# Splitting the final sample-output store into per-quarter transfers over the SP and ACT queues

A Trainium2 kernel in raw Bass, reviewed for correctness before it was run.

## The reference

~~~python
import jax, jax.numpy as jnp
from jax import lax
import numpy as np
D_MODEL = 1024
BATCH = 1
SEQ = 256
DEPTH = 1
DEC_BATCH = 8
DEC_SEQ = 4
PAST_LEN = 2048
PAGE_SIZE = 128
D_MIX = D_MODEL
D_CONV = D_MIX // 2
D_POOL = D_MIX - D_CONV
CONV_HEADS = 8
CONV_W = 3
POOL_WINDOWS = (2, 4, 8, 16)
N_POOL_GROUPS = len(POOL_WINDOWS)
POOL_GROUP = D_POOL // N_POOL_GROUPS
POOL_BUF = max(POOL_WINDOWS) - 1
D_IN = 3 * D_CONV + D_POOL
N_EXPERTS = 32
TOP_K = 4
D_FF = D_MODEL
SWIGLU_LIMIT = 7.0
SWIGLU_ALPHA = 1.702
EPS = 1e-5
kernel_name = "hymba_conv_pool_moe_step"
def rmsnorm(x, g):
    xf = x.astype(jnp.float32)
    y = xf * lax.rsqrt(jnp.mean(xf * xf, axis=-1, keepdims=True) + EPS)
    return (y * g.astype(jnp.float32)).astype(x.dtype)
def conv_mixer(pc, buf, conv_w):
    b_gate = pc[..., :D_CONV]
    c_gate = pc[..., D_CONV:2 * D_CONV]
    h = pc[..., 2 * D_CONV:]
    u = c_gate * h
    s = u.shape[1]
    up = jnp.concatenate([buf.astype(u.dtype), u], axis=1)
    y = up[:, 0:s] * conv_w[0]
    for k in range(1, CONV_W):
        y = y + up[:, k:k + s] * conv_w[k]
    return b_gate * y, up[:, -(CONV_W - 1):]
def pool_mixer(v, buf, start_pos, pool_w, pool_scale):
    s = v.shape[1]
    vp = jnp.concatenate([buf.astype(v.dtype), v], axis=1)
    vf = vp.astype(jnp.float32)
    cs = jnp.concatenate([jnp.zeros_like(vf[:, :1]), jnp.cumsum(vf, axis=1)], axis=1)
    hi = cs[:, POOL_BUF + 1:POOL_BUF + 1 + s]
    pos = (start_pos + jnp.arange(s, dtype=jnp.int32)).astype(jnp.float32)
    vfx = v.astype(jnp.float32)
    outs = []
    for g, w in enumerate(POOL_WINDOWS):
        sl = slice(g * POOL_GROUP, (g + 1) * POOL_GROUP)
        lo = cs[:, POOL_BUF + 1 - w:POOL_BUF + 1 - w + s, sl]
        cnt = jnp.minimum(jnp.float32(w), pos + 1.0)[None, :, None]
        outs.append((hi[..., sl] - lo) / cnt - vfx[..., sl])
    p = jnp.stack(outs, axis=2).astype(v.dtype)
    z = jnp.einsum('bsgc,gcd->bsgd', p, pool_w).reshape(v.shape)
    return z * pool_scale, vp[:, -POOL_BUF:]
def moe(x, router_w, router_b, w1, b1, w2, b2):
    shp = x.shape
    xt = x.reshape(-1, shp[-1])
    logits = xt.astype(jnp.float32) @ router_w.astype(jnp.float32) + router_b.astype(jnp.float32)
    vals, idx = lax.top_k(logits, TOP_K)
    gates = jax.nn.softmax(vals, axis=-1)
    combine = jnp.sum(jax.nn.one_hot(idx, N_EXPERTS, dtype=jnp.float32) * gates[..., None], axis=1)
    combine = combine.astype(x.dtype)
    acc = jnp.zeros_like(xt)
    for e in range(N_EXPERTS):
        gu = xt @ w1[e] + b1[e]
        gate = jnp.minimum(gu[:, :D_FF], SWIGLU_LIMIT)
        lin = jnp.clip(gu[:, D_FF:], -SWIGLU_LIMIT, SWIGLU_LIMIT)
        glu = gate * jax.nn.sigmoid(SWIGLU_ALPHA * gate)
        out = (glu * (lin + 1.0)) @ w2[e] + b2[e]
        acc = acc + combine[:, e:e + 1] * out
    return acc.reshape(shp)
def layer(x, conv_buf, pool_buf, start_pos, l, norm_mix_g, w_in, conv_w, pool_w, pool_scale,
          w_out, norm_ffn_g, router_w, router_b, exp_w1, exp_b1, exp_w2, exp_b2):
    xn = rmsnorm(x, norm_mix_g[l])
    proj = jnp.einsum('bsd,de->bse', xn, w_in[l])
    zc, new_conv = conv_mixer(proj[..., :3 * D_CONV], conv_buf, conv_w[l])
    zp, new_pool = pool_mixer(proj[..., 3 * D_CONV:], pool_buf, start_pos, pool_w[l], pool_scale[l])
    z = jnp.concatenate([zc, zp], axis=-1)
    x = x + jnp.einsum('bse,ed->bsd', z, w_out[l])
    x = x + moe(rmsnorm(x, norm_ffn_g[l]), router_w[l], router_b[l],
                exp_w1[l], exp_b1[l], exp_w2[l], exp_b2[l])
    return x, new_conv, new_pool
def setup_inputs(seed: int = 0) -> dict:
    key = jax.random.key(seed)
    ks = jax.random.split(key, 20)
    f = jnp.float32
    n = lambda k, s, sc: jax.random.normal(k, s, f) * sc
    return {
        "x_prompt": n(ks[0], (BATCH, SEQ, D_MODEL), 1.0),
        "x_sample": n(ks[1], (DEC_BATCH, DEC_SEQ, D_MODEL), 1.0),
        "state_conv": n(ks[2], (DEPTH, DEC_BATCH, CONV_W - 1, D_CONV), 1.0),
        "state_pool": n(ks[3], (DEPTH, DEC_BATCH, POOL_BUF, D_POOL), 1.0),
        "norm_mix_g": 1.0 + n(ks[4], (DEPTH, D_MODEL), 0.01),
        "w_in": n(ks[5], (DEPTH, D_MODEL, D_IN), D_MODEL ** -0.5),
        "conv_w": n(ks[6], (DEPTH, CONV_W, D_CONV), CONV_W ** -0.5),
        "pool_w": n(ks[7], (DEPTH, N_POOL_GROUPS, POOL_GROUP, POOL_GROUP), POOL_GROUP ** -0.5),
        "pool_scale": 1.0 + n(ks[8], (DEPTH, D_POOL), 0.1),
        "w_out": n(ks[9], (DEPTH, D_MIX, D_MODEL), D_MIX ** -0.5),
        "norm_ffn_g": 1.0 + n(ks[10], (DEPTH, D_MODEL), 0.01),
        "router_w": n(ks[11], (DEPTH, D_MODEL, N_EXPERTS), D_MODEL ** -0.5),
        "router_b": n(ks[12], (DEPTH, N_EXPERTS), 0.01),
        "exp_w1": n(ks[13], (DEPTH, N_EXPERTS, D_MODEL, 2 * D_FF), D_MODEL ** -0.5),
        "exp_b1": n(ks[14], (DEPTH, N_EXPERTS, 2 * D_FF), 0.01),
        "exp_w2": n(ks[15], (DEPTH, N_EXPERTS, D_FF, D_MODEL), D_FF ** -0.5),
        "exp_b2": n(ks[16], (DEPTH, N_EXPERTS, D_MODEL), 0.01),
        "final_norm_g": 1.0 + n(ks[17], (D_MODEL,), 0.01),
    }
def reference(x_prompt, x_sample, state_conv, state_pool, norm_mix_g, w_in, conv_w, pool_w,
              pool_scale, w_out, norm_ffn_g, router_w, router_b, exp_w1, exp_b1, exp_w2,
              exp_b2, final_norm_g):
    params = (norm_mix_g, w_in, conv_w, pool_w, pool_scale, w_out, norm_ffn_g,
              router_w, router_b, exp_w1, exp_b1, exp_w2, exp_b2)
    hp = x_prompt
    hs = x_sample
    cp_list, pp_list, cs_list, ps_list = [], [], [], []
    for l in range(DEPTH):
        zero_conv = jnp.zeros((x_prompt.shape[0], CONV_W - 1, D_CONV), x_prompt.dtype)
        zero_pool = jnp.zeros((x_prompt.shape[0], POOL_BUF, D_POOL), x_prompt.dtype)
        hp, ncp, npp = layer(hp, zero_conv, zero_pool, 0, l, *params)
        hs, ncs, nps = layer(hs, state_conv[l], state_pool[l], PAST_LEN, l, *params)
        cp_list.append(ncp); pp_list.append(npp)
        cs_list.append(ncs); ps_list.append(nps)
    y_prompt = rmsnorm(hp, final_norm_g)
    y_sample = rmsnorm(hs, final_norm_g)
    new_conv_prompt = jnp.stack(cp_list, axis=0)
    new_pool_prompt = jnp.stack(pp_list, axis=0)
    new_conv_sample = jnp.stack(cs_list, axis=0)
    new_pool_sample = jnp.stack(ps_list, axis=0)
    return (y_prompt, y_sample, new_conv_prompt, new_pool_prompt, new_conv_sample, new_pool_sample)
_drawn_inputs = setup_inputs
def setup_inputs(seed=0):
    import zlib
    import numpy as np
    out = dict(_drawn_inputs(seed))
    spreads = {}
    factors = {'router_b': 2.938, 'exp_b1': 8.0, 'exp_b2': 8.0, 'final_norm_g': 5.725}
    for name, (base, spread) in spreads.items():
        noise = np.random.default_rng([zlib.crc32(name.encode()), seed]).standard_normal(out[name].shape)
        drawn = base * np.exp(spread * noise) if base else spread * noise
        out[name] = __import__('jax').numpy.asarray(drawn.astype(out[name].dtype))
    for name, factor in factors.items():
        out[name] = (out[name] * factor).astype(out[name].dtype)
    return out
~~~

## The kernel before

This version passed the check below.

Parts that the change does not touch are left out, as marked.

~~~python
from contextlib import ExitStack
import concourse.bass as bass
from concourse import mybir
F32 = mybir.dt.float32
F32R = mybir.dt.float32r
BF16 = mybir.dt.bfloat16
I32 = mybir.dt.int32
U32 = mybir.dt.uint32
ALU = mybir.AluOpType
ACT = mybir.ActivationFunctionType
AX = mybir.AxisListType
P = 128
BANK = 512
SWIGLU_LIMIT = 7.0
SWIGLU_ALPHA = 1.702
EPS = 1e-5
TOP_K = 4
FILLERS = (3.0e38, 2.9e38, 2.8e38, 2.7e38)
WINDOWS = (2, 4, 8, 16)
SLOTS = 64
UNITS = 4
CHUNK = 4096
# ... lines 23 to 30 left out
def hybrid_moe_layer(nc, x_prompt, x_sample, state_conv, state_pool, norm_mix_g, w_in, conv_w,
                     pool_w, pool_scale, w_out, norm_ffn_g, router_w, router_b, exp_w1, exp_b1,
                     exp_w2, exp_b2, final_norm_g, y_prompt, y_sample, new_conv_prompt,
                     new_pool_prompt, new_conv_sample, new_pool_sample):
    _, NP, D = x_prompt.shape
    NB, NT, _ = x_sample.shape
    NS = NB * NT
    T = NP + NS
    DC, DPL = state_conv.shape[3], state_pool.shape[3]
    CB, PB = state_conv.shape[2], state_pool.shape[2]
    E = router_w.shape[2]
    F = exp_w2.shape[2]
    KD = D // P
    KC = DC // P
    NTILE = (T + P - 1) // P
    rows = [min(P, T - P * t) for t in range(NTILE)]
    NG = len(WINDOWS)
    PAIRS = E // 2
    HALF = PAIRS // 2
    ROUNDS = (T + SLOTS - 1) // SLOTS
    W1N = 2 * F // BANK
    YN = D // BANK
    assert NP == 2 * P and NS == 32 and D == F and DC == DPL and KC == NG and D % BANK == 0
    CL = CB + NP + NB * (CB + NT)
    PL = PB + NP + NB * (PB + NT)
    CS, PS = CB + NP, PB + NP
    CY = CL - CB
    ctx = ExitStack()
    with ctx:
        def sb(name, shape, dt=F32):
            return ctx.enter_context(nc.sbuf_tensor(name, shape, dt))
        def sem(name):
            return ctx.enter_context(nc.semaphore(name))
# ... lines 64 to 89 left out
        pick_logits = sb("pick_logits", [P, E + 1])
        ident = sb("ident", [P, P])
        before = sb("before", [P, P], F32R)
        ones = sb("ones", [P, P], F32R)
        place = nc.alloc_sbuf_tensor_at("place", [P, NTILE, 2, SLOTS], BF16, offset=nc.sbuf_base - 4 * 2 * P)
        slot_id = sb("slot_id", [P, SLOTS])
        vecs = sb("vecs", [P, 5 * KD])
        router_g = sb("router_g", [P, KD, E])
        bias_e = sb("bias_e", [P, E])
        fix = sb("fix", [P, NG, 16])
        ramp = sb("ramp", [P, 16])
        warm = sb("warm", [P, 1])
        sumsq = sb("sumsq", [P, 3, NTILE])
        sumsq_right = sb("sumsq_right", [P, NTILE])
        rms = sb("rms", [P, 3, NTILE])
        half = sb("half", [P, NTILE])
        logits = sb("logits", [P, NTILE, E + TOP_K])
        top8 = sb("top8", [P, NTILE, 4 * TOP_K])
        mask = sb("mask", [P, NTILE + 1, E], F32R)
        combine = sb("combine", [P, NTILE, E + 2])
        rank = sb("rank", [P, NTILE, E + 2])
        denom = sb("denom", [P, NTILE])
        most = sb("most", [P, 1])
        more_f = sb("more_f", [P, 1])
        more_i = sb("more_i", [P, 1], I32)
        psum = ctx.enter_context(nc.psum_tensor("psum", [P, 8, BANK], F32))
        flat_ring = ring[:].rearrange("p u e n -> p (u e n)")
        w_in_sb = flat_ring[:, 0:back_half].rearrange("p (j k n) -> p j k n", j=4, k=KD)
        w2_flat = flat_ring[:, back_half:2 * back_half]
        ring_w1 = ring[:].rearrange("p u a (j n) -> p u (a j) n", j=2)
        ring_flat = ring[:].rearrange("p u a n -> p u (a n)")
        ring_w2 = ring[:].rearrange("p u e (j n) -> p u e j n", j=4)
        w_out_sb = w2_flat[:, 0:KD * D].rearrange("p (k n) -> p k n", k=KD)
        at = KD * D
        def scratch(blocks, length):
            nonlocal at
            v = w2_flat[:, at:at + blocks * length].rearrange("p (k n) -> p k n", k=blocks)
            at += blocks * length
            return v
        u_pad = scratch(KC, CL)
        v_pad = scratch(NG, PL)
        sum_a = scratch(NG, PL)
        sum_b = scratch(NG, PL)
        conv_at = at
        conv_y = scratch(KC, CL)
        assert at <= back_half and KC * CL >= D
        flat_router = router_g[:].rearrange("p k e -> p (k e)")
        QUARTER = D // 4
        samples_acc = flat_router[:, 0:QUARTER]
        assert KD * E == QUARTER and 4 * NS == P and E == NS
        flat_rows = rows_all[:].rearrange("p a n -> p (a n)")
        flat_work = flat_rows[:, 7 * D:15 * D]
        gain_final = held[:, 0, 0:D]
        gain_samples = held[:, 0, D:D + QUARTER]
        others_at = 5 * D - NTILE * (2 * E + TOP_K)
        others = flat_work[:, others_at:others_at + NTILE * (E + TOP_K)].rearrange("p (t e) -> p t e", t=NTILE)
        shifted = flat_work[:, 5 * D - NTILE * E:5 * D].rearrange("p (t e) -> p t e", t=NTILE)
        flat_h = flat_work[:, 0:3 * D]
        flat_r = flat_work[:, 3 * D:6 * D]
        logit_parts = flat_r[:, 0:T]
        x_raw = flat_rows[:, 0:KD * T].rearrange("p (k n) -> p k n", k=KD)
        first_at = KD * T
        x_first = flat_rows[:, first_at:first_at + NTILE * D].rearrange("p (t n) -> p t n", t=NTILE)
        pooled_at = first_at + KC * T
        c_gate = flat_rows[:, first_at:pooled_at].rearrange("p (k n) -> p k n", k=KC)
        p_t = flat_rows[:, pooled_at:pooled_at + NG * PL].rearrange("p (k n) -> p k n", k=NG)
        assert first_at + NTILE * D <= 6 * D and pooled_at + NG * PL <= 6 * D
        rms_b = gain[:, 0:T]
        rms_sq = gain[:, T:2 * T]
        diag = gain[:, 2 * T:2 * T + NTILE * P].rearrange("p (t n) -> p t n", t=NTILE)
        x1_at = KD * D + CHUNK
        assert KC * CL + NG * 2 * T <= CHUNK
        x1_t = w2_flat[:, x1_at:x1_at + KD * T].rearrange("p (k n) -> p k n", k=KD)
        x1_sq_first = flat_rows[:, first_at + 2 * KC * T:first_at + 3 * KC * T].rearrange("p (k n) -> p k n", k=KC)
        x1_sq_rest = flat_work[:, 3 * D:3 * D + (KD - KC) * T].rearrange("p (k n) -> p k n", k=KD - KC)
        assert first_at + 3 * KC * T <= 6 * D
        assert x1_at + KD * T <= back_half - D
        x_parts = nc.alloc_sbuf_tensor_at("x_parts", [P, 2, KD, T], F32R, offset=work_at)
        w_high = nc.alloc_sbuf_tensor_at("w_high", [P, 3, DC], F32R, offset=work_at + 4 * 2 * KD * T)
        assert 2 * KD * T + 3 * DC <= 2 * 3 * D
        w_high_back = nc.alloc_sbuf_tensor_at("w_high_back", [P, DC], F32R, offset=back_at)
        w_high_place = nc.alloc_sbuf_tensor_at("w_high_place", [P, DC], F32R, offset=samples_thirds_at)
        before_made = nc.alloc_sbuf_tensor_at("before_made", [P, P], F32, offset=pick_b2_at)
        w_low = nc.alloc_sbuf_tensor_at("w_low", [P, 4, KD, DC], F32R, offset=ring_at)
        w_out_low = nc.alloc_sbuf_tensor_at("w_out_low", [P, KD, D], F32R, offset=ring_at + 4 * back_half)
        z_pool_parts = nc.alloc_sbuf_tensor_at("z_pool_parts", [P, NG, 2 * T], F32R, offset=ring_at + 4 * (back_half + KD * D + KC * CL))
        bias_parts = nc.alloc_sbuf_tensor_at("bias_parts", [P, 3, BANK], F32R, offset=bias_at)
        extra = flat_work[:, 6 * D:8 * D]
        pool_f = extra[:, 0:NG * P].rearrange("p (g n) -> p g n", g=NG)
        router_f = extra[:, 512:512 + KD * E].rearrange("p (k e) -> p k e", k=KD)
        vec_rows = extra[0:4 * KD, 768:768 + P]
        gain_rows = extra[0:KD // 4, 1536:1536 + 4 * P]
        cache_rows = extra[:, 0:DC]
        bias_high = [nc.alloc_sbuf_tensor_at(f"bias_high{i}", [P, BANK], F32R, offset=work_at + 4 * own)
                     for i, own in enumerate((2 * 2 * KC * T - KC * T, 2 * 2 * KC * T - KC * T + BANK, 6 * D + 1536))]
        gate_act = work[:, 3, :].rearrange("p (b n) -> p b n", b=2)
        sig = work[:, 7, :].rearrange("p (b n) -> p b n", b=2)
        x_normed = (work[:, 3, :], work[:, 5, :], work[0:NS, 7, :])
        place_first = flat_work[:, 6 * D:6 * D + NTILE * 2 * SLOTS].rearrange("p (t e n) -> p t e n", t=NTILE, e=2)
        middle = nc.alloc_sbuf_tensor_at("middle", [P, BANK], BF16, offset=work_at + 4 * (6 * D + NTILE * 2 * SLOTS))
        assert NTILE * 2 * SLOTS + BANK // 2 <= 768
        samples_out = rows_all[:, 2, 0:QUARTER]
        rest_back = nc.alloc_sbuf_tensor_at("rest_back", [P, BANK], F32, offset=back_at)
        rest = (psum[:, 5, :], rest_back[:])
        THIRDS = [(t, c) for c in (1, 0) for t in range(NTILE)]
# ... lines 195 to 202 left out
        HIGH, LOW = slice(0, T), slice(T, 2 * T)
        OUT_BLOCKS = [(k, n) for ks in (range(KC, KD), range(KC // 2), range(KC // 2, KC)) for n in range(YN) for k in ks]
        IN_BLOCKS = 4 * KD
# ... lines 206 to 211 left out
        v_first = flat_work[:, last_v:last_s].rearrange("p (k n) -> p k n", k=NG)
        v_last = flat_work[:, last_s:last_s + NG * NS].rearrange("p (k n) -> p k n", k=NG)
        u_first = ramp[:, 0:KC * CB].rearrange("p (k n) -> p k n", k=KC)
        assert last_s + NG * NS <= 6 * D + 1024
        squared = (w2_flat[:, conv_at:conv_at + D], gain, w2_flat[:, conv_at:conv_at + D])
        LOW_ON_DVE = (0,)
        IN_COLUMNS = (3, 1, 2, 0)
        IN_BANKS = (4, 0, 4, 0)
        def mix_bank(m):
            return (m + KC) % KD
        TILES = ((0, 0), (0, 1), (1, 0), (1, 1))
        SAMPLES = len(TILES)
        SPREADS = SAMPLES + 1
        LAST_BANKS = (2, 3, 6, 7, 4)
        MEAN_BANK = 5
        LAST_SEEDS = (0, 1, 2, 3)
        LAST_ORDER = (0, 1, SAMPLES, 2, 3)
        FINAL_DVE = (2, 3)
        FINAL_ACT = (0, 1)
        FIRST_BANKS = (7, 3, 6, 4)
        CACHE_BANK = 5
        TURNED_BANKS = ((0, 1, 7), (4, 5, 6))
        GROUPS_BANK = 2
        REST_ORDER = (2, 0, 1)
        FIRST_SQUARES, LAST_SQUARES = NTILE, NTILE + SPREADS
        G_MIX, CONV_W, SCALE, G_FFN = 0, KD, KD + 3 * KC, 2 * KD + 2 * KC
        assert G_FFN == 3 * KD
        G_OWN = 4 * KD
# ... lines 240 to 258 left out
        bias_landed = sem("bias_landed")
        stored = sem("stored")
        dve_step = sem("dve_step")
        pool_step = sem("pool_step")
# ... lines 263 to 351 left out
        final_act = sem("final_act")
        final_dve = sem("final_dve")
        block = ctx.enter_context(nc.Block())
        def gather_order(h, b):
# ... lines 356 to 360 left out
        def third(i, part):
            t, c = THIRDS[i]
            own = slice(c * BANK, (c + 1) * BANK)
            if t == 2:
                return samples_thirds[part * NS:(part + 1) * NS, own]
            return x_thirds[:, t, part, own]
        def high_buffer(c):
# ... lines 368 to 393 left out
        def _(sp):
# ... lines 395 to 459 left out
            def load_first(h, pair):
                for i in range(4):
                    sp.wait_ge(used, 12 * h + i - 3)
                    load_w1(pair, i, i)
            def load_period(h, b, pair, last=False, kept=False, half=False):
                first = 4 if b else -2
                for i in range(4):
                    sp.wait_ge(used, 12 * h + first + i - 3)
                    slot = (first + i) % UNITS
                    if last and i == 3:
# ... lines 470 to 475 left out
                for i in range(2):
                    sp.wait_ge(used, 12 * h + first + 4 + i - 3)
                    slot = (first + 4 + i) % UNITS
                    if last:
# ... lines 480 to 484 left out
            def load_second():
                sp.wait_ge(row_used, 1)
                load_w1(1, 0, 0, 0, 1, begun_landed[0])
                for i in range(2):
                    sp.wait_ge(half_used, i + 1)
                    load_w1(1, i, i, 0 if i else 1, 2, begun_landed[i])
                for i in range(2):
                    sp.wait_ge(used, i + 1)
                    load_w1(1, i, i, 2, 4)
                for i in range(2, 4):
                    sp.wait_ge(half_used, i + 1)
                    load_w1(1, i, i, 0, 2, begun_landed[i])
                    sp.wait_ge(used, i + 1)
                    load_w1(1, i, i, 2, 4)
                for i in range(2):
                    sp.wait_ge(half_used, 5 + i)
                    load_w2(0, i, 0, i)
                    sp.wait_ge(used, 5 + i)
                    load_w2(0, i, 1, i)
            def load_last(h):
                for i in range(2):
                    slot = (i - 2) % UNITS
                    sp.wait_ge(used, 12 * h - 2 + i - 3)
                    if i == 0:
                        load_w2_rows(PAIRS - 1, i, slot, 0, 2, half_landed[slot])
# ... lines 510 to 521 left out
                    load_held()
                if isinstance(r, int):
                    load_second()
                else:
                    load_period(h0, 1, 1)
                with nc.sync.Fori(1, HALF - 2) as m:
                    h = reg(nc.sync, r * HALF + m, ROUNDS * HALF)
                    load_period(h, 0, m * 2)
                    load_period(h, 1, m * 2 + 1)
                h6 = reg(nc.sync, r * HALF + HALF - 2, ROUNDS * HALF)
                load_period(h6, 0, PAIRS - 4)
                load_period(h6, 1, PAIRS - 3, half=True)
                h7 = reg(nc.sync, r * HALF + HALF - 1, ROUNDS * HALF)
                load_period(h7, 0, PAIRS - 2, kept=True)
                load_period(h7, 1, PAIRS - 1, last=True)
            def load_step(i, a):
                load_w1(0, i, i, 2 * a, 2 * a + 2, landed[i] if a else begun_landed[i])
            for i in range(2):
                for j in range(2):
                    sp.wait_ge(w_mix_used, KD * (2 * i + j + 1))
                    load_step(i, j)
            load_held()
            sp.wait_ge(z_conv_made, 1)
            load_late()
            sp.wait_ge(w_mix_used, IN_BLOCKS + KD)
            load_step(2, 1)
            sp.wait_ge(last_ready, 2)
            load_step(3, 0)
            sp.wait_ge(w_mix_used, IN_BLOCKS + KD + KC)
            load_w1(0, 2, 2, 0, 1, begun_landed[2])
            sp.wait_ge(w_mix_used, IN_BLOCKS + 2 * KD)
            load_w1(0, 2, 2, 1, 2, begun_landed[2])
            last_rows = exp_w1[0][1, 4 * P:8 * P, :].rearrange("(p j) n -> p (j n)", j=4)
            nc.sync.dma_start(ring_flat[:, 3, 7 * D:8 * D], last_rows[:, 7 * D:8 * D]).then_inc(quarter_landed, 16)
            sp.wait_ge(logit_parts_ready, 1)
            load_late_half()
            sp.wait_ge(x1_turned, 2 * NTILE + 1)
            nc.sync.dma_start(ring_flat[:, 3, 4 * D:7 * D], last_rows[:, 4 * D:7 * D]).then_inc(landed[3], 16)
            pairs(0)
            sp.wait_ge(counts_ready, 1)
            more = more_rounds(nc.sync)
            rounds_after_first(nc.sync, more, pairs)
            load_last(reg(nc.sync, more * HALF + HALF, ROUNDS * HALF))
            nc.sync.dma_start(gain_final, final_norm_g[None, :].to_broadcast([P, D])).then_inc(g_final_landed, 16)
            for q in range(4):
                nc.sync.dma_start(gain_samples[q * NS:(q + 1) * NS],
                                  final_norm_g[None, q * QUARTER:(q + 1) * QUARTER].to_broadcast([NS, QUARTER])
                                  ).then_inc(g_final_landed, 16)
            for t in range(2):
                sp.wait_ge(final_act, t + 1)
                sp.wait_ge(final_dve, t + 1)
                nc.sync.dma_start(y_prompt[0][t * P:(t + 1) * P, :], x_norm[:, t, :]).then_inc(stored, 16)
            sp.wait_ge(stored, 16 * 4)
            sp.wait_ge(cache_stored, 16 * 4)
        @block.tensor
        def _(pe):
            mm = nc.tensor.matmul
            def keep_awake(times, moving, bank=6):
                for _ in range(times):
                    mm(psum[:, bank, 0:moving.shape[-1]], ident[:], moving, start=True, stop=True)
            pe.wait_ge(consts_made, 1)
            keep_awake(8, ident[:])
            def turn_x(k, t):
                return nc.tensor.transpose(psum[:, k % 4, t * P:t * P + rows[t]],
                                           x_first[0:rows[t], t, k * P:(k + 1) * P],
                                           ident[0:rows[t], 0:rows[t]])
            for t in range(NTILE):
                if t == 2:
                    pe.wait_ge(vec_begun, 16)
                    nc.tensor.transpose(psum[:, 7, 0:KD], vec_rows[0:KD], ident[0:KD, 0:KD]).then_inc(front_t, 1)
                pe.wait_ge(x_landed[t], 16)
                for k in range(4):
                    last = turn_x(k, t)
                    if t == 2:
                        last.then_inc(x_t_ready, 1)
                if t < 2:
                    keep_awake(2, ident[:])
            keep_awake(5, ident[:])
            for j in range(4):
                at_bank = IN_BANKS[j]
                if j == 0:
                    pe.wait_ge(front_t_read, 1)
                elif j == 1:
                    pe.wait_ge(front_t_read, 7)
                    pe.wait_ge(x_raw_ready, KD)
                else:
                    pe.wait_ge(proj_read, j - 1)
                for k in range(KD):
                    if j == 0 and k == 0:
                        pe.wait_ge(x_low_ready, 1)
                    elif j == 0:
                        if k == 3:
                            for q in range(4, KD):
                                pe.wait_ge(x_raw_ready, q - 3)
                                for t in range(NTILE):
                                    last = turn_x(q, t)
                                last.then_inc(x_t_ready, 1)
                        if k == 7:
                            pe.wait_ge(x_raw_ready, KD)
                            pe.wait_ge(states_landed, 16 * 2)
                            for i in range(KC):
                                last = nc.tensor.transpose(psum[:, 0, 16 * i:16 * i + NB * CB],
                                                           conv_rows[:, i * P:(i + 1) * P], ident[0:NB * CB, 0:NB * CB])
                            last.then_inc(front_t, 1)
                            for i in range(NG):
# ... lines 627 to 717 left out
            for k in range(2):
                for q in range(4):
                    last = mm(psum[q * NS:(q + 1) * NS, GROUPS_BANK, k * P:(k + 1) * P], x1_t[:, 2 * q + k, NP:T],
                              ident[:], start=True, stop=True, skip_group_check=True)
            last.then_inc(x1_turned, 1)
# ... lines 723 to 743 left out
            def gather_block(c, k):
                own = slice((4 * c + k) * P, (4 * c + k + 1) * P)
                out = psum[:, 6 + c, k * P:(k + 1) * P]
                for t in range(2):
                    for part in range(3):
                        mm(out, x_thirds[:, t, part, own], place[:, t],
                           start=(k + t + part == 0), stop=False, skip_group_check=True)
                return mm(out, samples_thirds[0:3 * NS, own], place[0:3 * NS, 2],
                          start=False, stop=True, skip_group_check=True)
            def gather(h, b):
# ... lines 754 to 763 left out
            def gather_first(ks):
# ... lines 765 to 770 left out
                for k in ks:
                    mm(psum[:, FIRST_BANKS[k], 0:P], normed(2)[:, k * P:(k + 1) * P], place_first[0:NS, 2],
                       start=False, stop=True).then_inc(first_ready, 1)
            def gather_right():
# ... lines 775 to 794 left out
            def turn_caches():
# ... lines 796 to 798 left out
                for i in range(KC):
# ... lines 800 to 802 left out
                    turn(psum[64:64 + PB, CACHE_BANK, own], v_first[:, i, :])
                    last = turn(psum[96:96 + NS, CACHE_BANK, own], v_last[:, i, :])
                last.then_inc(cache_ready, 1)
            def first_product(h, b, i, j, first=False, split=False, kept=None, halves=False, half=None):
# ... lines 807 to 891 left out
            def return_part(b, j, bank, y, start, stop):
                if j == SAMPLES:
                    for q in range(4):
                        last = mm(psum[q * NS:(q + 1) * NS, bank, 0:QUARTER], back[:, b, NP:T].bitcast(F32),
                                  y[:, q // 2, (q % 2) * QUARTER:(q % 2 + 1) * QUARTER].bitcast(F32),
                                  start=start, stop=stop, skip_group_check=True)
                    return last
# ... lines 899 to 972 left out
            def finish(h7, h8, end=False):
# ... lines 974 to 999 left out
                if end:
# ... lines 1001 to 1010 left out
                    for q in range(4):
                        last = mm(psum[q * NS:(q + 1) * NS, MEAN_BANK, 0:1], pick_table[:, 0:E], sumsq[:, 2, 2:3],
                                  start=True, stop=True, skip_group_check=True)
                    last.then_inc(samples_meaned, 1)
# ... lines 1015 to 1067 left out
        def _(act):
            A = nc.scalar.activation
            nc.scalar.dma_start(x_first[:, 1, :], x_prompt[0][P:2 * P, :]).then_inc(x_landed[1], 16)
            nc.scalar.dma_start(vec_rows[G_MIX:G_MIX + KD, :],
                                norm_mix_g[0].rearrange("(k c) -> k c", c=P)).then_inc(vec_begun, 16)
            nc.scalar.dma_start(x_first[0:NS, 2, :], x_sample.rearrange("b t d -> (b t) d")).then_inc(x_landed[2], 16)
            act.wait_ge(presets_made, 1)
            A(warm[:], half[:, 0:1], ACT.Square)
# ... lines 1076 to 1120 left out
            square_x(2)
            nc.scalar.dma_start(new_pool_sample[0][:, 0:PB - NT, :], state_pool[0][:, NT:PB, :]).then_inc(stored, 16)
            high_parts(6, IN_BLOCKS + 2)
            act.wait_ge(z_pool_ready, 1)
# ... lines 1125 to 1148 left out
            def copy_groups():
                act.wait_ge(x1_turned, 3)
                A(samples_acc, psum[:, GROUPS_BANK, 0:QUARTER], ACT.Copy).then_inc(x_half_copied, 1)
            def copy_half(t):
                act.wait_ge(x1_turned, t + 1)
                A(x_acc[0:rows[t], t, 0:BANK], psum[0:rows[t], TURNED_BANKS[0][t], :], ACT.Copy).then_inc(x_half_copied, 1)
            def norm_left(t, first):
                if t == 2:
                    act.wait_ge(x1_turned, 4)
                    src = psum[0:NS, TURNED_BANKS[0][t], :]
                else:
                    act.wait_ge(x_half_copied, t + 1)
# ... lines 1161 to 1190 left out
            def lower(i):
                t, c = THIRDS[i]
                act.wait_ge(rest_ready, i + 1)
                if t == 2:
                    if i > 2:
                        act.wait_ge(thirds_ready, 3)
                        act.wait_ge(middle_moved, 1)
                    A(middle[0:NS], rest[i % 2][0:NS], ACT.Copy).then_inc(middle_ready, 1)
                    act.wait_ge(middle_ready, i + 1)
                    A(third(i, 1), middle[0:NS], ACT.Copy).then_inc(middle_moved, 1)
                else:
                    A(third(i, 1), rest[i % 2], ACT.Copy).then_inc(middle_ready, 1)
# ... lines 1203 to 1217 left out
            def copy_caches():
                act.wait_ge(cache_ready, 1)
                for at_row, n in ((0, CB), (32, NB * CB), (64, PB), (96, NS)):
                    last = A(cache_rows[at_row:at_row + n], psum[at_row:at_row + n, CACHE_BANK, :], ACT.Copy)
                last.then_inc(cache_read, 1)
            def store_caches():
# ... lines 1224 to 1227 left out
                nc.scalar.dma_start(new_pool_prompt[0, 0], cache_rows[64:64 + PB]).then_inc(cache_stored, 16)
                nc.scalar.dma_start(new_pool_sample[0][:, PB - NT:PB, :], cache_rows[96:96 + NS]).then_inc(cache_stored, 16)
            def sigmoids(h, b):
                for c in range(2):
# ... lines 1232 to 1258 left out
            def finish(h8):
                act.wait_ge(back_read, 2 * h8)
                high_y(h8, 0, 12 * h8, y_bank=0)
            def round_of(r):
                h0 = reg(nc.scalar, r * HALF, ROUNDS * HALF)
                if isinstance(r, int):
                    copy_first(2)
                    copy_first(3)
                    for i in range(1, len(THIRDS)):
                        lower(i)
                        if i + 2 < len(THIRDS):
                            upper(i + 2)
                    for k in range(4, KD):
                        copy_first(k)
                else:
                    finish(h0)
                    copy_gathered(h0, 0)
                period(h0, 0, first=True)
                period(h0, 1)
                with nc.scalar.Fori(1, HALF - 2) as m:
                    h = reg(nc.scalar, r * HALF + m, ROUNDS * HALF)
                    period(h, 0)
                    period(h, 1)
                h6 = reg(nc.scalar, r * HALF + HALF - 2, ROUNDS * HALF)
                period(h6, 0)
                period(h6, 1)
                h7 = reg(nc.scalar, r * HALF + HALF - 1, ROUNDS * HALF)
                period(h7, 0)
                period(h7, 1, final=True)
            round_of(0)
            act.wait_ge(counts_ready, 1)
            more = more_rounds(nc.scalar)
            rounds_after_first(nc.scalar, more, round_of)
            h8 = reg(nc.scalar, more * HALF + HALF, ROUNDS * HALF)
            finish(h8)
            for n, j in enumerate(LAST_ORDER):
                if j == SAMPLES:
                    act.wait_ge(last_added, 1)
                    A(work[:, 2, 0:QUARTER], samples_acc, ACT.Square, scale=D ** -0.5,
                      accum_out=sumsq[:, 2, 2:3]).then_inc(squares, 1)
                    continue
                c, t = TILES[j]
                act.wait_ge(spread, 10 * h8 - 9 + n)
                A(work[:, t, c * BANK:(c + 1) * BANK], psum[:, LAST_BANKS[j], :], ACT.Square, scale=D ** -0.5,
                  accum_out=sumsq_right[:, t:t + 1] if c else sumsq[:, 2, t:t + 1]).then_inc(squares, 1)
            act.wait_ge(rms_ready, 4)
            for i, j in enumerate(FINAL_ACT):
                c, t = TILES[j]
                act.wait_ge(gained, i + 1)
                own = x_norm[:, t, c * BANK:(c + 1) * BANK]
                A(own, own, ACT.Copy, scale=rms[:, 2, t:t + 1]).then_inc(final_act, 1)
            act.wait_ge(final_dve, 3)
            nc.scalar.dma_start(y_sample.rearrange("b t (q n) -> q (b t) n", q=4), samples_out).then_inc(stored, 16)
        @block.vector
        def _(dve):
            V = nc.vector
            step = Counter(dve_step)
            def then(ins):
                step.inc(ins)
                dve.wait_ge(dve_step, step.now())
            V.memset(sumsq[:], 1.0)
            V.memset(sumsq_right[:], 0.0)
            V.memset(rms[:], 1.0)
            V.memset(half[:], -0.5)
            V.memset(logits[:, :, 0:E], -3.0e38)
            for i in range(TOP_K):
                V.memset(logits[:, :, E + i:E + i + 1], FILLERS[i])
                V.memset(top8[:, :, 2 * i + 1:2 * i + 2], FILLERS[i])
            V.memset(rank[:], 0.0)
            V.memset(combine[:], 0.0)
            V.memset(mask[:].bitcast(F32), 0.0)
            V.memset(pick_logits[:], 0.0)
            V.memset(pick_b1[:].bitcast(F32), 0.0)
            V.memset(pick_table[:], 0.0).then_inc(presets_made, 1)
            dve.wait_ge(presets_made, 1)
            dve.wait_ge(consts_made, 1)
            for c in range(W1N):
                last = V.tensor_copy(pick_table[c * E:(c + 1) * E, 0:E], ident[c * E:(c + 1) * E, c * E:(c + 1) * E])
            for c in range(2):
                V.tensor_copy(pick_logits[c * E:(c + 1) * E, 0:E], ident[c * E:(c + 1) * E, c * E:(c + 1) * E])
            for c in (2, 3):
                V.tensor_copy(pick_logits[c * E:(c + 1) * E, E:E + 1], ident[c * E:(c + 1) * E, c * E:c * E + 1])
            then(last)
            def picked(pair):
                return pick_table[:, bass.ds(pair * 2, 2)].unsqueeze(2).to_broadcast([P, 2, SLOTS])
            def pick_w1(pair):
                for c in range(2):
                    own = slice(2 * E * c, 2 * E * (c + 1))
                    last = V.tensor_copy(pick_b1[own, :, c * SLOTS:(c + 1) * SLOTS], picked(pair)[own])
                last.then_inc(picked_b1, 1)
            pick_w1(0)
            dve.wait_ge(consts_made, 2)
            then(V.reciprocal(ramp[:], ramp[:]))
            for g, w in enumerate(WINDOWS):
                V.tensor_scalar(fix[:, g, :], ramp[:], float(w), 1.0, ALU.mult, ALU.max)
            dve.wait_ge(front_t, 1)
            V.tensor_copy(vecs[:, 0:KD], psum[:, 7, 0:KD]).then_inc(front_t_read, 1)
            dve.wait_ge(front_t_read, 1)
            def low_x(k):
                dve.wait_ge(x_high_ready, k + 1)
                V.scalar_tensor_tensor(out=x_parts[:, 1, k, :], in0=psum[:, k % 4, 0:T],
                                       scalar=vecs[:, G_MIX + k:G_MIX + k + 1],
                                       in1=x_parts[:, 0, k, :].bitcast(F32), op0=ALU.mult,
                                       op1=ALU.subtract).then_inc(x_low_ready, 1)
            def raw_x(k):
# ... lines 1364 to 1392 left out
            V.tensor_copy(rms_b[:, 0:NP].rearrange("p (t n) -> p t n", t=2), psum[:, 4:6, T:T + P])
            then(V.tensor_copy(rms_b[:, NP:T], psum[:, 6, T:T + NS]))
            V.tensor_tensor(rms_sq, rms_b, rms_b, ALU.mult).then_inc(rms_b_ready, 1)
            dve.wait_ge(rms_b_ready, 1)
# ... lines 1397 to 1474 left out
            def build_place(h, b, pair):
# ... lines 1476 to 1478 left out
                else:
                    V.tensor_tensor(place_first[:, 0:2], slots_of()[:, 0:2], own(rank, pair)[:, 0:2],
                                    ALU.is_equal).then_inc(first_place_ready, 1)
                    V.tensor_tensor(place_first[0:NS, 2], slots_of()[0:NS, 2], own(rank, pair)[0:NS, 2],
                                    ALU.is_equal).then_inc(place_ready, 1)
            dve.wait_ge(logits_ready, 1)
            sums_t = psum[:, 3, 0:64 * NTILE].rearrange("p (t c) -> p t c", t=NTILE)
            V.tensor_scalar(rms[:, 1, 0:2], sums_t[:, 0:2, E], 1.0 / D, EPS, ALU.mult, ALU.add)
            V.tensor_scalar(rms[0:NS, 1, 2:3], sums_t[0:NS, 2, E:E + 1], 1.0 / D, EPS, ALU.mult,
                            ALU.add).then_inc(mean_ready, 1)
            dve.wait_ge(rms_ready, 2)
# ... lines 1490 to 1522 left out
            def add_spread(h, b, j):
                dve.wait_ge(spread, 10 * h + 5 * b - 9 + j)
                if j == SAMPLES:
                    V.tensor_tensor(samples_acc, samples_acc, psum[:, 6 + j % 2, 0:QUARTER],
                                    ALU.add).then_inc(spread_read, 1)
                    return
# ... lines 1529 to 1594 left out
            def finish_last(h8):
# ... lines 1596 to 1598 left out
                dve.wait_ge(spread, 10 * h8 - 9 + LAST_ORDER.index(SAMPLES))
                V.tensor_tensor(samples_acc, samples_acc, psum[:, LAST_BANKS[SAMPLES], 0:QUARTER],
                                ALU.add).then_inc(last_added, 1)
                gain_last(FINAL_ACT[1])
                dve.wait_ge(samples_meaned, 1)
                V.tensor_scalar(rms[:, 2, 2:3], psum[:, MEAN_BANK, 0:1], EPS, None, ALU.add)
            def round_of(r):
# ... lines 1606 to 1613 left out
                if isinstance(r, int):
# ... lines 1615 to 1620 left out
                    for part in (1, 2):
                        last = V.tensor_copy(rank[part * NS:(part + 1) * NS, 2, 0:E], rank[0:NS, 2, 0:E])
                    then(last)
                    V.tensor_tensor(place[:], slots_of(), own(rank, 0), ALU.is_equal).then_inc(place_right_ready, 1)
# ... lines 1625 to 1634 left out
                    def take_middle(i):
                        t, c = THIRDS[i]
                        dve.wait_ge(middle_ready, i + 1)
                        V.tensor_tensor(third(i, 2), rest[i % 2][0:rows[t]], middle[0:NS] if t == 2 else third(i, 1),
                                        ALU.subtract).then_inc(thirds_ready, 1)
                    dve.wait_ge(x_rest_copied, 2)
# ... lines 1641 to 1668 left out
            for j in FINAL_DVE:
                own = last_place(j)
                V.scalar_tensor_tensor(out=x_norm[own], in0=psum[:, LAST_BANKS[j], :], scalar=rms[:, 2, own[1]:own[1] + 1],
                                       in1=gain_final[own[0], own[2]], op0=ALU.mult, op1=ALU.mult).then_inc(final_dve, 1)
            V.scalar_tensor_tensor(out=samples_out, in0=samples_acc, scalar=rms[:, 2, 2:3], in1=gain_samples,
                                   op0=ALU.mult, op1=ALU.mult).then_inc(final_dve, 1)
        @block.gpsimd
        def _(pool):
            G = nc.gpsimd
# ... lines 1678 to 1714 left out
INPUTS = ["x_prompt", "x_sample", "state_conv", "state_pool", "norm_mix_g", "w_in", "conv_w", "pool_w",
          "pool_scale", "w_out", "norm_ffn_g", "router_w", "router_b", "exp_w1", "exp_b1", "exp_w2",
          "exp_b2", "final_norm_g"]
def kernel(**inputs):
# ... lines 1719 to 1723 left out
    for name in INPUTS:
        a = np.ascontiguousarray(inputs[name])
        arrays[f"in_{name}"] = a
        aps.append(nc.dram_tensor(f"in_{name}", a.shape, mybir.dt.from_np(a.dtype), kind="ExternalInput").ap())
    xp, xs, sc, sp = (inputs[n].shape for n in ("x_prompt", "x_sample", "state_conv", "state_pool"))
    shapes = [xp, xs, (sc[0], xp[0]) + tuple(sc[2:]), (sp[0], xp[0]) + tuple(sp[2:]), sc, sp]
    for i, shape in enumerate(shapes):
        aps.append(nc.dram_tensor(f"out_{i}", tuple(shape), F32, kind="ExternalOutput").ap())
# ... lines 1732 to 1735 left out
~~~

## The change

The normalised sample rows sit in SBUF as four column quarters stacked on 128 partitions, and one ACT transfer used to write them all to `y_sample`. The change stores each quarter with its own plain two-dimensional transfer. SP issues quarters 2 and 3, and ACT issues quarters 0 and 1, so the tail of the kernel shares the issue work. SP also waits for the vector engine's last result before it issues its two quarters, and the final completion count is raised to cover the added stores.

~~~diff
--- before.py
+++ after.py
@@ -138,8 +138,9 @@
         samples_acc = flat_router[:, 0:QUARTER]
         assert KD * E == QUARTER and 4 * NS == P and E == NS
         flat_rows = rows_all[:].rearrange("p a n -> p (a n)")
         flat_work = flat_rows[:, 7 * D:15 * D]
+        sample_rows = y_sample.rearrange("b t n -> (b t) n")
         gain_final = held[:, 0, 0:D]
         gain_samples = held[:, 0, D:D + QUARTER]
         others_at = 5 * D - NTILE * (2 * E + TOP_K)
         others = flat_work[:, others_at:others_at + NTILE * (E + TOP_K)].rearrange("p (t e) -> p t e", t=NTILE)
@@ -570,9 +571,13 @@
             for t in range(2):
                 sp.wait_ge(final_act, t + 1)
                 sp.wait_ge(final_dve, t + 1)
                 nc.sync.dma_start(y_prompt[0][t * P:(t + 1) * P, :], x_norm[:, t, :]).then_inc(stored, 16)
-            sp.wait_ge(stored, 16 * 4)
+            sp.wait_ge(final_dve, 3)
+            for q in (2, 3):
+                nc.sync.dma_start(sample_rows[:, q * QUARTER:(q + 1) * QUARTER],
+                                  samples_out[q * NS:(q + 1) * NS]).then_inc(stored, 16)
+            sp.wait_ge(stored, 16 * 6)
             sp.wait_ge(cache_stored, 16 * 4)
         @block.tensor
         def _(pe):
             mm = nc.tensor.matmul
@@ -1307,9 +1312,11 @@
                 act.wait_ge(gained, i + 1)
                 own = x_norm[:, t, c * BANK:(c + 1) * BANK]
                 A(own, own, ACT.Copy, scale=rms[:, 2, t:t + 1]).then_inc(final_act, 1)
             act.wait_ge(final_dve, 3)
-            nc.scalar.dma_start(y_sample.rearrange("b t (q n) -> q (b t) n", q=4), samples_out).then_inc(stored, 16)
+            for q in (0, 1):
+                nc.scalar.dma_start(sample_rows[:, q * QUARTER:(q + 1) * QUARTER],
+                                    samples_out[q * NS:(q + 1) * NS]).then_inc(stored, 16)
         @block.vector
         def _(dve):
             V = nc.vector
             step = Counter(dve_step)
~~~

## The check

The check is the build for the chip, then a run in the instruction-level simulator with its race detector on. The run must end, and the outputs must be finite and agree with the reference within bounds. The ways it can end:

A. it passes
B. a data race: two accesses to the same memory (SBUF, PSUM or DRAM) that nothing orders, a PSUM bank conflict among them
C. a semaphore race: a wait that different increments can meet, or an increment or clear that is not ordered with a wait and can change what the wait sees
D. deadlock or hang: instructions wait on each other for ever, whether the build finds the cycle, the simulator stops, or the run times out
E. NaN or inf turns up in an output or on the way
F. wrong values: finite, but they differ from the reference by more than the check allows
G. a read of memory that was never written or still holds another tile's data, or an access out of bounds
H. the build refuses the kernel: no space, an operand or instruction that the hardware rules do not allow, or a check of the builder such as low-precision accumulation
I. the chip stops the program with an error

## The review, before the run

**Completion count on `stored` (least trusted).** Every visible increment of this semaphore is 16, and the total can be counted for both versions.

Before the change:
- ACT's early copy `new_pool_sample[0][:, 0:PB - NT, :]` gives 16.
- The two `y_prompt` stores on SP give 32.
- The single `y_sample` store on ACT gives 16.
- The total is 64, and `sp.wait_ge(stored, 16 * 4)` asked for all of it. Such a wait can be met in only one way, and the match with the total also suggests that no left-out line increments `stored`.

After the change:
- The pool copy still gives 16 and `y_prompt` still gives 32.
- SP's loop `for q in (2, 3)` gives 32.
- ACT's loop `for q in (0, 1)` gives 32, where ACT used to give 16.
- The total is 7 × 16 = 112, but SP waits with `sp.wait_ge(stored, 16 * 6)`, which is 96.

The raise from 4 to 6 covers SP's two new transfers but not the second transfer that ACT now issues.

**What the shortfall means.** No edge orders the seven completions. SP issues four of the transfers and ACT issues three, and the kernel has no other wait on `stored`. ACT's two quarters start after `act.wait_ge(final_dve, 3)`, and SP's start after the same value, so the four run side by side.

By the count alone, the value 96 can be reached with any one of the seven still open, or with several partly complete. The Trainium skill's page "DMA: Bandwidth & Descriptors" says that the engines of one transfer finish independently. It also says that when transfers in flight share a semaphore, one transfer's early increments can fill another's count. The wait therefore does not establish that any particular store has landed, and at least one increment is unordered with it. SP can leave the block while a quarter of `y_sample` is still being written.

A race detector that examines semaphores should report this even if the simulated bytes arrive in time. That is more likely than wrong values, because a simulator normally finishes the transfers already queued.

**Order of `samples_out`.** The vector engine writes it and gives the third `final_dve` increment. `FINAL_DVE = (2, 3)` gives the first two, and the samples instruction gives the third. Both issuing engines wait for 3, and both only read the buffer. Safe.

**`y_prompt` stores.** Their waits on `final_act` and `final_dve` at `t + 1` are unchanged. SP's added `final_dve` wait comes after they are issued. Safe.

**Deadlock.** The added wait needs only vector work that already gated ACT's store. Nothing on the vector engine waits for SP's stores. The final wait asks for less than the total, so it can always be met. Safe.

**Layout.** `samples_out` is `[128, 256]`, with quarter q on partitions 32q to 32q+31. `sample_rows` is `[32, 1024]`, and columns 256q to 256q+255 receive that quarter. This is the same mapping as the old `"b t (q n) -> q (b t) n"`. Both sides are F32 `[32, 256]` with a contiguous last dimension.

**DRAM overlap.** The four destinations interleave by row but share no element. The `new_pool_sample` stores already interleave in the same way, on two semaphores, in the version that passed. A DRAM race between the quarters is unlikely.

**Other buffers.** No PSUM bank, matmul group or compute instruction changes. `sample_rows` is only a view and takes no space. `cache_stored` keeps its count of 4. Numerics are untouched.

**Build.** These are ordinary SP and ACT copies with no cast. The slices start at partitions 0, 32, 64 and 96. No refusal is expected.

The one open place is the final wait, 96 against 112.

Chances: A 14%, B 4%, C 74%, D 2%, E 1%, F 2%, G 1%, H 1%, I 1%.

Forecast: C.

## The result

The version failed with a semaphore race.

~~~text
SemaphoreRace: SP (I-738) waits for semaphore $131 stored >= 96, which can be met by Activation (I-5495) (incremented it to 16), SP (I-730) (incremented it to 32), SP (I-733) (incremented it to 48), SP (I-735) (incremented it to 64), Activation (I-6268) (incremented it to 80), SP (I-736) (incremented it to 96) and also by SP (I-730) (incremented it to 32), SP (I-733) (incremented it to 48), SP (I-735) (incremented it to 64), Activation (I-6268) (incremented it to 80), SP (I-736) (incremented it to 96), Activation (I-6269) (incremented it to 112): on hardware the wait may pass after either.
~~~

## The repair

A later version passed the same check. Against the failing version:

~~~diff
--- before.py
+++ after.py
@@ -570,19 +570,19 @@
                                   ).then_inc(g_final_landed, 16)
             for t in range(2):
                 sp.wait_ge(final_act, t + 1)
                 sp.wait_ge(final_dve, t + 1)
                 nc.sync.dma_start(y_prompt[0][t * P:(t + 1) * P, :], x_norm[:, t, :]).then_inc(stored, 16)
             sp.wait_ge(final_dve, 3)
             for q in (2, 3):
                 nc.sync.dma_start(sample_rows[:, q * QUARTER:(q + 1) * QUARTER],
                                   samples_out[q * NS:(q + 1) * NS]).then_inc(stored, 16)
-            sp.wait_ge(stored, 16 * 6)
+            sp.wait_ge(stored, 16 * 7)
             sp.wait_ge(cache_stored, 16 * 4)
         @block.tensor
         def _(pe):
             mm = nc.tensor.matmul
             def keep_awake(times, moving, bank=6):
                 for _ in range(times):
                     mm(psum[:, bank, 0:moving.shape[-1]], ident[:], moving, start=True, stop=True)
             pe.wait_ge(consts_made, 1)
             keep_awake(8, ident[:])
~~~

## Why

The fault is the number in `sp.wait_ge(stored, 16 * 6)`, set against the transfers that raise `stored`.

**Before the change.** Four transfers raised it by 16 each:
- ACT's early copy into `new_pool_sample[0][:, 0:PB - NT, :]`;
- the two `y_prompt` stores on SP;
- the one `y_sample` store on ACT.

They sum to 64, and the wait asked for `16 * 4`. A wait for the whole sum can be met in only one way, by all four.

**After the change.** ACT's single `y_sample` store became the loop `for q in (0, 1)`, and SP gained the loop `for q in (2, 3)`. The transfers are now:
- one early copy on ACT, 16;
- two `y_prompt` stores on SP, 32;
- two quarters on SP, 32;
- two quarters on ACT, 32.

That is seven transfers and 112. The store count rose by three, since one store became four, but the wait rose only by two, to 96. It is one transfer short.

**How the message follows.** It lists four increments by SP and three by Activation, which agrees with this count. In code order SP's four are the two `y_prompt` stores, I-730 and I-733, and then quarters 2 and 3, I-735 and I-736. Activation's three in code order are the early copy, I-5495, then quarter 0, I-6268, and quarter 1, I-6269.

The first set that meets 96 is everything except I-6269. The second is everything except I-5495. Six increments of 16 reach 96 in both cases.

ACT issues I-5495 long before I-6269, but issue order does not order completions, and no printed wait holds ACT's quarters back until the early copy has landed. The detector therefore accepts either as the one still open. SP's I-738 can pass while quarter 1 of `y_sample` is still in flight. The message names two such sets; the same arithmetic leaves other transfers open too, but the tool does not list them.

**The repair.** It changes one line, to `sp.wait_ge(stored, 16 * 7)`. The wait now equals the full sum of 112, so only all seven together can meet it. That cures the fault rather than hiding it: once SP passes, every transfer counted on `stored` has landed. The repaired version passed the same check.

The rest of the change was kept as it was and needed no mending. That covers the `sample_rows` view, the slices of `samples_out`, the added `sp.wait_ge(final_dve, 3)` and the division of quarters between SP and ACT. `sp.wait_ge(cache_stored, 16 * 4)` is a separate semaphore with an unchanged count.

**What stays open.** The failing version's report shows no output values, so whether its outputs would have matched the reference is not settled. What, if anything, waits for outstanding transfers after the block ends is not shown either.

## On a chip

It could do harm: SP's wait on `stored` could pass with a store to an output still in flight, and no printed line makes any engine wait for that store afterwards. That a count short of the full sum does not say which transfer has landed rests on the Trainium skill's page "DMA: Bandwidth & Descriptors". Whether the end of the program would wait for the store anyway, and so keep the output whole, is not shown.

## The review in hindsight

The review was right. The deciding step was to total the increments on both sides of the change instead of reading the new lines alone: 64 against `16 * 4` before, then "7 × 16 = 112, but SP waits with `sp.wait_ge(stored, 16 * 6)`, which is 96". It also gave the reason for the gap, that the raise covered SP's two transfers but not the second one on ACT, and the repair confirms this.

It then had to choose between a semaphore race and wrong values. It chose the race because a detector that examines semaphores should report the short count even if the bytes arrive in time, and the tool did report two sets that meet 96.

Two statements went further than the evidence. That "the kernel has no other wait on `stored`" was stated flatly, although it can be read only from the printed lines. That "a simulator normally finishes the transfers already queued" was given without support. Neither affected the outcome.

## What to carry to other kernels

When a change splits one transfer into several, or moves some of them to another queue, recount every increment on the completion semaphore across all engines and compare the sum with the final wait. Where no other wait orders the transfers, a final wait below the sum can be met by more than one set of them, so it does not prove that any particular one has landed. Early transfers on the same semaphore belong in the count, because they raise it too, and issue order on a queue does not order completions.
